# A change to a kernel

A Trainium2 kernel in raw Bass. Each change is traced through the code before it is run; then its result is given, and at the end why.

## The inputs

From the reference program:

~~~python
D_MODEL = 1024
BATCH = 1
SEQ = 256
DEPTH = 4
CHUNK = 64
Q_BLOCK = 128
N_MIXERS = 3
N_FOX = (DEPTH + 2) // 3
N_GLA = (DEPTH + 1) // 3
N_HGRN = DEPTH // 3
EPS = 1e-6
FOX_HEADS = 16
FOX_HEAD_DIM = D_MODEL // FOX_HEADS
FOX_IN = 4 * D_MODEL + FOX_HEADS
GLA_HEADS = 4
GLA_DK = D_MODEL // 2 // GLA_HEADS
GLA_DV = D_MODEL // GLA_HEADS
GLA_RANK = 16
GLA_TAU = 16.0
GLA_IN = 2 * GLA_HEADS * GLA_DK + 2 * D_MODEL + GLA_RANK
HGRN_EXPAND = 128
HGRN_HEADS = D_MODEL // HGRN_EXPAND
HGRN_DV = D_MODEL // HGRN_HEADS
HGRN_IN = 4 * D_MODEL
PEER_HEADS = 8
PEER_NKEYS = 128
PEER_EXPERTS = PEER_NKEYS * PEER_NKEYS
PEER_DQ = 256
PEER_TOPK = 16
PEER_TOKEN_BLOCK = 128
kernel_name = "hybrid_fox_gla_hgrn2_peer_trunk"
_drawn_inputs = setup_inputs
def setup_inputs(seed: int = 0) -> dict:
    key = jax.random.key(seed)
    ks = jax.random.split(key, 24)
    nrm = jax.random.normal
    D = D_MODEL
    f32 = jnp.float32
    return {
        "x": nrm(ks[0], (BATCH, SEQ, D), f32),
        "norm_mix": 1.0 + 0.05 * nrm(ks[1], (DEPTH, D), f32),
        "norm_ffn": 1.0 + 0.05 * nrm(ks[2], (DEPTH, D), f32),
        "fox_w_in": nrm(ks[3], (N_FOX, D, FOX_IN), f32) * D ** -0.5,
        "fox_b_f": 2.0 + 0.5 * nrm(ks[4], (N_FOX, FOX_HEADS), f32),
        "fox_q_gain": 1.0 + 0.05 * nrm(ks[5], (N_FOX, FOX_HEAD_DIM), f32),
        "fox_k_gain": 1.0 + 0.05 * nrm(ks[6], (N_FOX, FOX_HEAD_DIM), f32),
        "fox_w_out": nrm(ks[7], (N_FOX, D, D), f32) * D ** -0.5,
        "gla_w_in": nrm(ks[8], (N_GLA, D, GLA_IN), f32) * D ** -0.5,
        "gla_w_up": nrm(ks[9], (N_GLA, GLA_RANK, GLA_HEADS * GLA_DK), f32) * GLA_RANK ** -0.5,
        "gla_b_alpha": 0.1 * nrm(ks[10], (N_GLA, GLA_HEADS * GLA_DK), f32),
        "gla_out_gain": 1.0 + 0.05 * nrm(ks[11], (N_GLA, GLA_HEADS, GLA_DV), f32),
        "gla_w_out": nrm(ks[12], (N_GLA, D, D), f32) * D ** -0.5,
        "hgrn_w_in": nrm(ks[13], (N_HGRN, D, HGRN_IN), f32) * D ** -0.5,
        "hgrn_lb_logits": 0.5 * nrm(ks[14], (DEPTH, D), f32),
        "hgrn_out_gain": 1.0 + 0.05 * nrm(ks[15], (N_HGRN, HGRN_HEADS, HGRN_DV), f32),
        "hgrn_w_out": nrm(ks[16], (N_HGRN, D, D), f32) * D ** -0.5,
        "peer_w_q": nrm(ks[17], (DEPTH, D, PEER_HEADS * PEER_DQ), f32) * D ** -0.5,
        "peer_sub_keys": nrm(ks[18], (DEPTH, PEER_HEADS, 2, PEER_NKEYS, PEER_DQ // 2), f32) * (PEER_DQ // 2) ** -0.5,
        "peer_u": nrm(ks[19], (DEPTH, PEER_EXPERTS, D), f32) * D ** -0.5,
        "peer_v": nrm(ks[20], (DEPTH, PEER_EXPERTS, D), f32) * (PEER_HEADS * PEER_TOPK) ** -0.5,
    }
def setup_inputs(seed=0):
    import zlib
    import numpy as np
    out = dict(_drawn_inputs(seed))
    spreads = {}
    factors = {'fox_k_gain': 2.739}
    for name, (base, spread) in spreads.items():
        noise = np.random.default_rng([zlib.crc32(name.encode()), seed]).standard_normal(out[name].shape)
        drawn = base * np.exp(spread * noise) if base else spread * noise
        out[name] = __import__('jax').numpy.asarray(drawn.astype(out[name].dtype))
    for name, factor in factors.items():
        out[name] = (out[name] * factor).astype(out[name].dtype)
    return out
~~~

## The kernel

This version passes the check below. Parts that the changes do not touch are left out, as marked.

~~~python
from contextlib import ExitStack
import numpy as np
import concourse.bass as bass
from concourse import mybir
ALU = mybir.AluOpType
ACT = mybir.ActivationFunctionType
F32 = mybir.dt.float32
F32R = mybir.dt.float32r
U32 = mybir.dt.uint32
BF16 = mybir.dt.bfloat16
F16 = mybir.dt.float16
AX = mybir.AxisListType
P = 128
D = 1024
SEQ = 256
TT = SEQ // P
DC = D // P
DEPTH = 4
EPS = 1e-6
NEG = -1e30
FOX_HEADS, FOX_DH = 16, 64
# ... lines 22 to 26 left out
HALF = NCH // 2
# ... lines 28 to 31 left out
RAW, HI, LO = 4, 4, 2
EARLY = range(6)
LATE = range(6, DC)
# ... lines 35 to 40 stand in the diff
PICKS_AT = 60
CAND_BLOCKS = ((0, 2, 16, 0), (2, 5, 8, 32), (5, 16, 2, 56))
NCAND = 78
# ... lines 44 to 47 left out
GROUPS = {"fox": 4, "gla": 3, "hgrn": 4}
SMALL = {"fox": 1, "gla": 1, "hgrn": 0}
POWERS = {"fox": 5, "gla": 4, "hgrn": 4}
HEADS = {"fox": FOX_HEADS, "gla": GLA_HEADS, "hgrn": HGRN_HEADS}
# ... lines 52 to 55 left out
class Plan:
    def __init__(self):
        self.layers = []
        n = ev = tq = gu = fox = pw = 0
        for l, kind in enumerate(KIND):
            L = {"l": l, "kind": kind, "ev": ev, "tq": tq, "gu": gu, "fox": fox, "lin": l - fox, "pw": pw}
            L["small"] = n
# ... lines 63 to 86 left out
GATE_AT = (GROUPS["fox"] - 1) * DC
PIECES = 2 * DC
PRM = {}
# ... lines 90 to 92 left out
    PRM[_name] = _at
# ... lines 94 to 118 left out
def build(nc, stream, x, prm_d, wup_d, sk_d, out):
    N = PLAN.slabs
    with ExitStack() as ctx:
# ... lines 122 to 127 left out
        xhi, xlo = xx[:, :, 0, :], xx[:, :, 1, :]
# ... lines 129 to 150 left out
        ps = ctx.enter_context(nc.psum_tensor("ps", [P, 8, 512], F32))
        s_raw = [sem(f"s_raw{i}") for i in range(RAW)]
        s_hi, s_lo, s_used = sem("s_hi"), sem("s_lo"), sem("s_used")
        s_x, s_prm, s_const = [sem(f"s_x{tt}") for tt in range(TT)], sem("s_prm"), sem("s_const")
        s_tp, s_xhi, s_xlo = sem("s_tp"), sem("s_xhi"), sem("s_xlo")
        s_dg, s_rr, s_xt, s_nhi, s_nlo = sem("s_dg"), sem("s_rr"), sem("s_xt"), sem("s_nhi"), sem("s_nlo")
        s_fin, s_res, s_ssa, s_ss, s_sq = (sem(n) for n in ("s_fin", "s_res", "s_ssa", "s_ss", "s_sq"))
# ... lines 158 to 175 left out
        s_cev = sem("s_cev")
# ... lines 177 to 251 left out
        def log_gate(L, h, tt=None):
# ... lines 253 to 258 left out
        def _(sp):
            for tt in range(TT):
                sp.dma_start(resid[:, tt, :], x[tt * P:(tt + 1) * P, :]).then_inc(s_x[tt], 16)
            for s in range(RAW):
                sp.dma_start(raw[:, s, :], stream[s]).then_inc(s_raw[s], 16)
            def load(n, s):
                sp.wait_ge(s_lo, n - RAW + 1)
                sp.dma_start(raw[:, s, :], stream[bass.ds(n, 1)].rearrange("o p c -> p (o c)")
                             if not isinstance(n, int) else stream[n]).then_inc(s_raw[s], 16)
# ... lines 268 to 278 left out
            def load_half_columns(n0):
                for j in range(DC):
                    n, nh, c = n0 + j, j // 4, 2 * (j % 4)
                    sp.wait_ge(s_lo, n - RAW + 1)
                    sp.dma_start(raw[:, n % RAW, :].rearrange("p (c w) -> p c w", c=2),
                                 stream[n0 + c:n0 + c + 2, :, nh * 512:(nh + 1) * 512].rearrange("c p w -> p c w")
                                 ).then_inc(s_raw[n % RAW], 16)
            def load_values_last(n0):
                for j in range(2 * DC):
                    n = n0 + j
                    sp.wait_ge(s_lo, n - RAW + 1)
                    sp.dma_start(raw[:, n % RAW, :], stream[n0 + (j + DC) % (2 * DC)]).then_inc(s_raw[n % RAW], 16)
            at = RAW
            for L in PLAN.layers:
                if L["kind"] == "fox":
                    n0 = L["in"] + GATE_AT
                    load_run(at, n0)
                    load_half_columns(n0)
                    at = n0 + DC
                else:
                    n0 = L["in"] + (GROUPS[L["kind"]] - 2) * DC
                    load_run(at, n0)
# ... lines 301 to 309 stand in the diff
        def _(pool):
            chain = [0]
# ... lines 312 to 317 left out
            nc.gpsimd.affine_select(out=ident[:], in_=ident[:], compare_op=ALU.not_equal, fill=1.0,
                                    base=0, pattern=[[-1, P]], channel_multiplier=1).then_inc(s_const, 1)
# ... lines 320 to 324 left out
            link(nc.gpsimd.affine_select(out=BIG0[:, 0:P], in_=BIG0[:, 0:P], compare_op=ALU.is_ge, fill=0.0,
                                         base=0, pattern=[[1, P]], channel_multiplier=-1))
            link(nc.gpsimd.tensor_copy(nur[:], BIG0[:, 0:P]))
            link(nc.gpsimd.iota(BIG0[:, P:P + 2 * TOPK], pattern=[[1, TOPK], [0, 2]], base=0, channel_multiplier=0,
                                allow_small_or_imprecise_dtypes=True))
            link(nc.gpsimd.tensor_copy(iap[:].rearrange("p a b -> p (a b)"), BIG0[:, P:P + 2 * TOPK]))
            link(nc.gpsimd.iota(BIG0[:, 0:P], pattern=[[1, P]], base=0, channel_multiplier=0,
# ... lines 332 to 334 left out
            link(nc.gpsimd.affine_select(out=maskb[:], in_=maskb[:], compare_op=ALU.is_ge, fill=NEG,
                                         base=0, pattern=[[-1, P]], channel_multiplier=1))
            nc.gpsimd.memset(sm[:, 59:60], 0.0).then_inc(s_const, 1)
            def keep(ap, pattern, base, cm):
                link(nc.gpsimd.affine_select(out=ap, in_=ap, compare_op=ALU.is_ge, fill=0.0,
                                             base=base, pattern=pattern, channel_multiplier=cm))
            norms = [0]
            def norm_power(out_, in_):
                norms[0] += 1
                pool.wait_ge(s_ss, norms[0])
                nc.gpsimd.tensor_tensor(out_, in_, minus_half.broadcast_to([P, in_.shape[1]]), ALU.pow).then_inc(s_sq, 1)
            def split_first(n0):
                for n in (n0, n0 + 1):
                    if n:
                        pool.wait_ge(s_lo, n)
                    pool.wait_ge(s_hi, n + 1)
                    if n >= LO:
                        pool.wait_ge(s_used, n - LO + 1)
                    nc.gpsimd.tensor_tensor(lo[:, n % LO, :], raw[:, n % RAW, :], hi[:, n % HI, :],
                                            ALU.subtract).then_inc(s_lo, 1)
# ... lines 355 to 364 left out
            def linear_constants():
# ... lines 366 to 385 left out
                    keep(m[:, :, 1, :], blk, h - 1, -1)
                link(nc.gpsimd.affine_select(out=MK[:, 7, :], in_=MK[:, 7, :], compare_op=ALU.not_equal,
# ... lines 388 to 394 stand in the diff
                    pool.dma_start(WUP[0:GLA_RANK + 1, :], wup_d).then_inc(s_wup, 16)
                norm_power(MIX_SCALE, sm[:, 2:4])
# ... lines 397 to 408 left out
                else:
                    for tt in range(TT):
                        pool.wait_ge(s_used, L["out"] - 2 + tt)
# ... lines 412 to 419 left out
        def _(act):
# ... lines 421 to 425 left out
            def round_slab(n, base):
                k = base % RAW
                act.wait_ge(s_raw[k], landed(n, base))
                if not (isinstance(n, int) and n < HI):
                    act.wait_ge(s_used, n - HI + 1)
                nc.scalar.copy(hi[:, base % HI, :], raw[:, k, :]).then_inc(s_hi, 1)
            def landed(n, base):
                return 16 * (n // RAW + 1) if isinstance(n, int) else (n + (RAW - base % RAW)) * (16 // RAW)
            def transposed(tau, gain, chunks=range(DC)):
                for c in chunks:
                    act.wait_ge(s_tp, DC * tau + (c | 1) + 1)
                    nc.scalar.activation(xhi[:, c, :], ps[:, c // 2, (c % 2) * SEQ:(c % 2 + 1) * SEQ], ACT.Copy,
                                         scale=1.0 if gain is None else prm[:, gain + c:gain + c + 1]
                                         ).then_inc(s_xhi, 1)
            def squares(r):
                act.wait_ge(s_res, 4 * r + 4)
# ... lines 442 to 445 left out
            def evacuate(L, g):
# ... lines 447 to 451 left out
                act.wait_ge(s_used, L["in"] + DC * (g + 1))
# ... lines 453 to 459 left out
            def project_in(L):
                G = GROUPS[L["kind"]]
# ... lines 462 to 482 left out
            def evacuate_values(L, tt):
                g = GROUPS[L["kind"]] - 1
                act.wait_ge(s_used, L["in"] + DC * (g + 1))
# ... lines 486 to 489 left out
            def rounded_log_gate(L, h):
                act.wait_ge(s_used, L["in"] + (GROUPS[L["kind"]] - 1) * DC + h + 1)
# ... lines 492 to 543 left out
            def fox(L):
                f = L["fox"]
                b0 = FOX_HEADS * f
                for h in range(FOX_HEADS + 1):
                    if h < FOX_HEADS:
# ... lines 549 to 558 left out
                        if g >= 2:
                            act.wait_ge(s_pv, b0 + g - 1)
                        nc.scalar.copy(PTB[:, g % 2, :], ps[:, 2 + g % 2, 0:3 * P]).then_inc(s_pte, 1)
# ... lines 562 to 568 stand in the diff
            def late_gates(L):
                f = L["fox"]
                act.wait_ge(s_fg, 4 * f + 4)
                v = PR[:, :, 3 * D + 512:4 * D]
                nc.scalar.activation(v, v, ACT.Sigmoid).then_inc(s_fe, 1)
            def linear(L):
                kind, H_ = L["kind"], HEADS[L["kind"]]
                dv = D // H_
                banks = L["banks"]
                U = 2 * H_
                for u in range(U + 2):
                    if u == U + 1:
                        transposed(3 * L["l"] + 1, PRM[kind + "_gain"], EARLY)
                    if u < U:
# ... lines 583 to 586 left out
                        nc.scalar.activation(EB[:, u % 2].rearrange("p l t -> p (l t)"),
                                             ps[:, banks["decays"]:banks["decays"] + 2, :].rearrange("p b c -> p (b c)"),
# ... lines 589 to 593 left out
                        if u == U - 1:
                            round_slab(L["out"] + 1, L["out"] + 1)
                    if u >= 2 and u % 2 == 0:
                        h = u // 2 - 1
                        act.wait_ge(s_gs, L["gu"] + u)
                        nc.scalar.copy(CS[:, h % 2, :], ps[:, banks["cross"], (h % 2) * P:(h % 2 + 1) * P]).then_inc(s_gc, 1)
                    if u >= 2:
# ... lines 601 to 603 left out
                        o = ps[:, banks["values"], (w % 2) * 256:(w % 2) * 256 + dv]
                        nc.scalar.activation(XN[:, tt, h * dv:(h + 1) * dv], o, ACT.Square,
                                             accum_out=sm[:, 8 + w:9 + w])
                        nc.scalar.copy(PR[:, tt, h * dv:(h + 1) * dv], o).then_inc(s_go, 1)
            ab = {"da": 0}
# ... lines 609 to 619 stand in the diff
                else:
                    project_in(L)
                    linear(L)
                gain = None if kind == "fox" else PRM[kind + "_gain"]
                early, late = HALVES if kind == "fox" else (EARLY, LATE)
# ... lines 625 to 628 left out
                round_slab(ahead, ahead)
                transposed(3 * l + 1, gain, late)
                for n in range(ahead + 1, L["wq"] + 2):
                    round_slab(n, n)
                transposed(3 * l + 2, PRM["ffn"] + DC * l)
                for c in range(2 * PH):
                    round_slab(L["wq"] + c + 2, L["wq"] + c + 2)
                    if c == 1:
                        squares(2 * l + 1)
                    if c < SUMMED:
                        act.wait_ge(s_used, L["wq"] + c + 1)
                        nc.scalar.copy(QT[:, c, :], ps[:, QUERY_BANKS[c % 3], SEQ:2 * SEQ]).then_inc(s_qc, 1)
                act.wait_ge(s_used, L["wq"] + 2 * PH)
                nc.scalar.copy(QT[:, SUMMED:2 * PH, :].rearrange("p c t -> p (c t)"),
                               ps[:, QUERY_BANKS[SUMMED % 3], :]).then_inc(s_cev, 1)
                n0 = L["u"]
                for q in range(4):
                    act.wait_ge(s_xt, DC * l + 2 * q + 2)
                    nc.scalar.copy(xhi[:, 2 * q:2 * q + 2, :], XT[:, 2 * q:2 * q + 2, :]).then_inc(s_nhi, 1)
                def u_pair(i, s):
                    act.wait_ge(s_used, i * 4 + (L["u"] + s + 1))
                    nc.scalar.activation(H[:, bass.ds(i * 4 + (s - 1), 2), :].rearrange("p c t -> p (c t)"),
                                         ps[:, 4 + s // 2, :], ACT.Gelu).then_inc(s_cev, 1)
                def u_steps(j0, j1):
                    with act.Fori(j0 // 4, j1 // 4) as i:
                        for s in range(4):
                            round_slab(i * 4 + (n0 + s + 2), n0 + s + 2)
                            if s % 2:
                                u_pair(i, s)
# ... lines 658 to 669 stand in the diff
                def corrections(i, b):
                    act.wait_ge(s_used, i * 4 + (L["u"] + 2 * b + 2))
                    nc.scalar.copy(sum_of(b), ps[:, U_BANKS[2 * b]:U_BANKS[2 * b] + 2, SEQ:2 * SEQ]).then_inc(s_uc, 1)
                def gelu_sums(i, b):
                    act.wait_ge(s_uh, i * 2 + (HALF // 2 * (l - 1) + b + 1))
                    nc.scalar.activation(H[:, bass.ds(i * 4 + 2 * b, 2), :].rearrange("p c t -> p (c t)"),
                                         sum_of(b).rearrange("p c t -> p (c t)"), ACT.Gelu).then_inc(s_cev, 1)
                def sum_step(i, s, first=False):
                    round_slab(i * 4 + (n0 + s + 2), n0 + s + 2)
# ... lines 679 to 693 left out
                n0 = L["v"]
                def round_w(j, s, wait=True):
                    if wait:
                        act.wait_ge(s_used, j + (n0 - 3))
                    nc.scalar.copy(xhi[:, s, :], chunk(j)).then_inc(s_whi, 1)
                for half in range(2):
                    j0 = half * HALF
                    act.wait_ge(s_hm, GL * l + 2 + (half + 1) * GB)
                    for s in range(2):
                        if half == 0:
                            act.wait_ge(s_xfree, 2 * l + s + 1)
                        round_w(j0 + s, s, wait=half == 1)
# ... lines 706 to 708 left out
                    def v_step(i, s, k):
# ... lines 710 to 712 left out
                        if not isinstance(i, int) or i == 0 or s < 2:
                            round_w(k + (j0 + 2), (s + 2) % 4, wait=not (isinstance(i, int) and half == 0 and k < 2))
# ... lines 715 to 718 left out
        def _(dve):
# ... lines 720 to 728 left out
            def split_slab(n, base):
                dve.wait_ge(s_hi, n + 1)
                if not (isinstance(n, int) and n < LO):
                    dve.wait_ge(s_used, n - LO + 1)
                nc.vector.tensor_tensor(lo[:, base % LO, :], raw[:, base % RAW, :], hi[:, base % HI, :],
                                        ALU.subtract).then_inc(s_lo, 1)
            def transposed(tau, gain, chunks=range(DC)):
                for c in chunks:
                    dve.wait_ge(s_xhi, DC * tau + (c | 1) + 1)
                    nc.vector.scalar_tensor_tensor(
                        out=xlo[:, c, :], in0=ps[:, c // 2, (c % 2) * SEQ:(c % 2 + 1) * SEQ],
                        scalar=1.0 if gain is None else prm[:, gain + c:gain + c + 1], in1=xhi[:, c, :],
                        op0=ALU.mult, op1=ALU.subtract).then_inc(s_xlo, 1)
            def mean_squares(out_, in_, n):
                nc.vector.tensor_scalar(out_, in_, 1.0 / n, EPS, ALU.mult, ALU.add).then_inc(s_ss, 1)
# ... lines 744 to 757 stand in the diff
            def scale_diagonals(stage):
                dve.wait_ge(s_sq, ab["rows"])
                scale = {"mix": MIX_SCALE, "ffn": FFN_SCALE}[stage]
# ... lines 761 to 767 left out
            def scaled_chunk(l, c):
                gain = PRM["ffn"] + DC * l + c
# ... lines 770 to 772 left out
            def query_sum(l, c):
                dve.wait_ge(s_qc, SUMMED * l + c + 1)
                nc.vector.tensor_tensor(QT[:, c, :], ps[:, QUERY_BANKS[c % 3], 0:SEQ], QT[:, c, :],
                                        ALU.add).then_inc(s_qs, 1)
            def scaled_low(l, q):
                dve.wait_ge(s_nhi, 4 * l + q + 1)
                w = slice(2 * q, 2 * q + 2)
                nc.vector.tensor_tensor(xlo[:, w, :], XT[:, w, :], xhi[:, w, :], ALU.subtract).then_inc(s_nlo, 1)
            def forget_gates(L):
                bias = prm[0:FOX_HEADS, PRM["bf"] + L["fox"]:PRM["bf"] + L["fox"] + 1]
                dve.wait_ge(s_used, L["small"] + 1)
                scale_rows("mix", 1)
                link(nc.vector.tensor_tensor(LFT[0:16, :], ps[0:16, 0, 0:SEQ], RB["mix"][0:16, :], ALU.mult))
# ... lines 786 to 794 left out
            def norm_qk(L, k):
# ... lines 796 to 818 left out
                if k == 13:
# ... lines 820 to 822 left out
                    nc.vector.tensor_copy(LFD.rearrange("p t (a h) -> p t a h", h=FOX_HEADS), v.unsqueeze(2).broadcast_to(
                        [P, TT, P // FOX_HEADS, FOX_HEADS])).then_inc(s_lfc, 1)
# ... lines 825 to 839 left out
            def fox_core(L):
# ... lines 841 to 850 left out
                def gate_out_of_psum(half):
                    dve.wait_ge(s_used, gate_slab + 4 * (half + 1))
                    for tt in range(TT):
                        nc.vector.tensor_scalar(sig(half)[:, tt, :], ps[:, 6 + tt, :], MIX_SCALE[:, tt:tt + 1],
                                                -87.0 if half == 0 else None, ALU.mult,
                                                *((ALU.max,) if half == 0 else ())).then_inc(s_fg, 1)
# ... lines 857 to 859 left out
                def inverse(q):
                    join()
                    w = sig(0)[:, :, q * P:(q + 1) * P]
                    mark(nc.vector.reciprocal(w, w))
# ... lines 864 to 876 left out
                for h in range(FOX_HEADS + 2):
                    if h < FOX_HEADS:
                        dve.wait_ge(s_s, b0 + h + 1)
                        nc.vector.tensor_reduce(NM[:, h, 0:1], ps[:, h % 2, 0:P], AX.X, ALU.max, negate=True)
                        nc.vector.tensor_reduce(NM[:, h, 1:2], ps[:, h % 2, P:3 * P], AX.X, ALU.max,
                                                negate=True).then_inc(s_mx, 1)
# ... lines 883 to 898 stand in the diff
                transposed(3 * l + 1, None, HALVES[0])
                dve.wait_ge(s_fe, 2 * f + 2)
                gate_heads(8, FOX_HEADS)
                for n in range(L["out"] + 2, L["out"] + 4):
                    split_slab(n, n)
                transposed(3 * l + 1, None, HALVES[1])
            def gla_gates(L, k):
                lg = LG[:, :, 0:512]
                if k == 4:
                    dve.wait_ge(s_used, L["small"] + 1)
                    dve.wait_ge(s_low, 1)
                    scale_rows("mix", 1)
                    nc.vector.tensor_tensor(LOWT[0:GLA_RANK, :], ps[0:GLA_RANK, 0, 0:SEQ], RB["mix"][0:GLA_RANK, :],
# ... lines 912 to 946 left out
            def hgrn_bound_rows():
                dve.wait_ge(s_lbr, 1)
                nc.vector.tensor_copy(LBR.rearrange("p (b c) -> p b c", b=2), ps[:, 0:2, :]).then_inc(s_lbc, 1)
                nc.vector.tensor_scalar(OML.rearrange("p (b c) -> p b c", b=2), ps[:, 0:2, :], -1.0, 1.0,
                                        ALU.mult, ALU.add).then_inc(s_lbc, 1)
                dve.wait_ge(s_lbc, 2)
            def hgrn_gates(L, k):
# ... lines 954 to 959 left out
                if k in (22, 23):
                    tt = k - 22
                    join()
                    nc.vector.tensor_tensor(SCR2[:, tt, :], SCR2[:, tt, :], LBR, ALU.add).then_inc(s_da, 1)
                    ab["da"] += 1
                if k in (24, 25):
                    tt = k - 24
                    dve.wait_ge(s_da, ab["da"])
                    nc.vector.tensor_scalar(PR[:, tt, D:2 * D], SCR2[:, tt, :], -1.0, 1.0,
                                            ALU.mult, ALU.add).then_inc(s_hk, 1)
# ... lines 970 to 979 left out
            def linear_core(L):
                kind, H_ = L["kind"], HEADS[L["kind"]]
                dv = D // H_
                banks = L["banks"]
# ... lines 984 to 998 left out
                for u in range(U + 1):
# ... lines 1000 to 1025 left out
                    if u >= 1:
# ... lines 1027 to 1029 left out
                        half = ps[:, banks["scores"][w % 2]:banks["scores"][w % 2] + 2, :].rearrange("p b (l t) -> p b l t", t=P)
# ... lines 1031 to 1036 left out
                        nc.vector.copy_predicated(slots, picked[:, 0:4, :], half[:, 0]).then_inc(s_gm, 1)
                        dve.wait_ge(s_gs, g + 1)
                        dve.wait_ge(s_gm, g + 1)
                        ins = nc.vector.copy_predicated(slots, picked[:, 4:8, :], half[:, 1])
                        if kind == "gla":
                            link(ins)
                            ins = nc.vector.tensor_tensor(SS[:, w % 2], slots[:, 0:2, :], slots[:, 2:4, :], ALU.add)
                        ins.then_inc(s_gr, 1)
                gain, tau = PRM[kind + "_gain"], 3 * L["l"] + 1
                transposed(tau, gain, EARLY[:2])
                dve.wait_ge(s_go, L["gu"] + U)
                late = mean_squares(sm[:, 24 + UA:24 + U], sm[:, 8 + UA:8 + U], dv)
                transposed(tau, gain, EARLY[2:])
# ... lines 1050 to 1055 stand in the diff
                    mark(nc.vector.max(val[:, c, 0:8], src(c)))
                    spend(ns)
                join()
# ... lines 1059 to 1150 left out
            def split_w(k, n, s):
                dve.wait_ge(s_whi, n)
                nc.vector.tensor_tensor(xlo[:, s, :], chunk(k), xhi[:, s, :], ALU.subtract).then_inc(s_wlo, 1)
            def pairs(v, n):
# ... lines 1155 to 1157 left out
            def key_one_hots(i, half, at):
                dve.wait_ge(s_g, i + (at + 2))
                nc.vector.tensor_tensor(ohg[:, 1].rearrange("p t (a b) -> p t a b", b=2),
                                        pairs(iota16[:, half * HALF:(half + 1) * HALF], HALF),
                                        of_tokens(e2p, i, HALF), ALU.is_equal).then_inc(s_eq, 1)
            def row_one_hots(i):
                nc.vector.tensor_tensor(oh1[:].rearrange("p t (a b) -> p t a b", b=2), pairs(iota16[:], P),
# ... lines 1165 to 1171 left out
            def weigh(i, half, at):
                dve.wait_ge(s_g, i + (at + 3))
                v = H[:, half * HALF:(half + 1) * HALF, bass.ds(i * TB, TB)]
# ... lines 1175 to 1178 left out
            for tt in range(TT):
                dve.wait_ge(s_x[tt], 16)
                nc.vector.memset(sm[:, 60 + tt:61 + tt], 0.0).then_inc(s_res, 2)
            dve.wait_ge(s_prm, 16)
# ... lines 1183 to 1189 stand in the diff
                    nc.vector.memset(LOWT[0:32, :], 1.0).then_inc(s_low, 1)
                dve.wait_ge(s_lo, L["small"] + 2)
                for n in range(L["small"], L["in"] + GATE_AT + 1 if kind == "fox" else L["out"]):
                    k = n - L["in"]
                    if n >= L["small"] + 2:
                        split_slab(n, n)
                    if k == 2:
                        row_means(2 * l)
                    if k == 3 and kind != "hgrn":
                        scale_diagonals("mix")
# ... lines 1200 to 1219 left out
                            low_log_gate(L, 2 * k - 59)
                if kind == "fox":
# ... lines 1222 to 1228 stand in the diff
                dve.wait_ge(s_lo, L["wq"] + 2)
                for n in range(L["wq"] + 2, L["u"]):
                    k = n - L["wq"]
                    split_slab(n, n)
# ... lines 1233 to 1243 left out
                def feed():
                    split_slab(fed[0], fed[0])
# ... lines 1246 to 1278 left out
                for half in range(2):
                    n0 = (L["u"] + HALF, L["v"])[half]
# ... lines 1281 to 1283 left out
                    def sums(n, b):
                        dve.wait_ge(s_uc, n)
                        w = H[:, NCH - 4 + b:NCH - 2 + b, :]
                        nc.vector.tensor_tensor(w, ps[:, U_BANKS[b]:U_BANKS[b] + 2, 0:SEQ], w, ALU.add).then_inc(s_uh, 1)
                    def g_step(i, s, k):
# ... lines 1289 to 1294 left out
                        if half == 1 and first and s == 0:
                            sums(HALF // 2 * (l + 1), 2)
                        if half == 1 and not (isinstance(k, int) and k == HALF - 1):
                            split_w(k + 1, k + (NCH * l + 2), (s + 1) % 4)
                        if s == 1:
                            if first:
                                dve.wait_ge(s_cev, (1 + HALF) * l + 1 + HALF // 2 * (half + 1))
                            weigh(i, half, at)
# ... lines 1303 to 1309 left out
                n0 = L["v"] + HALF
                dve.wait_ge(s_wlo, NCH * l + HALF)
                split_w(HALF, NCH * l + HALF + 1, 0)
                def v_step(i, s, k):
                    if not (isinstance(k, int) and k == HALF - 1):
# ... lines 1315 to 1321 stand in the diff
                nc.tensor.matmul(out_, lh, rh, start=start, stop=False)
                nc.tensor.matmul(out_, lh, rl, start=False, stop=False)
                return nc.tensor.matmul(out_, ll, rh, start=False, stop=stop)
            def row_step(n, base, c, bank, start, stop, tau=None, banks=None, free=()):
                if tau is not None:
                    pe.wait_ge(s_xlo, DC * tau + c + 1)
                pe.wait_ge(s_lo, n + 1)
                for tt in range(TT):
                    t = slice(tt * P, (tt + 1) * P)
                    for nh in range(2):
                        w = slice(nh * 512, (nh + 1) * 512)
                        o = bank + 2 * tt + nh if banks is None else banks[2 * tt + nh]
                        if free:
                            pe.wait_ge(*free[2 * tt + nh])
# ... lines 1336 to 1346 stand in the diff
                    if c in freed:
                        ins.then_inc(s_xfree, 1)
                ins.then_inc(s_used, 1)
            def sum_col_step(n, base, bank, freed=(), tau=None):
                pe.wait_ge(s_lo, n + 1)
                for c in range(DC):
                    if tau is not None:
                        pe.wait_ge(s_xlo, DC * tau + c + 1)
                    w = slice(c * P, (c + 1) * P)
                    nc.tensor.matmul(ps[:, bank, :], hi[:, base % HI, w], xx[:, c, :, :].rearrange("p a t -> p (a t)"),
                                     start=c == 0, stop=False)
                    ins = nc.tensor.matmul(ps[:, bank, 0:SEQ], lo[:, base % LO, w], xhi[:, c, :],
                                           start=False, stop=c == DC - 1)
                    if c in freed:
                        ins.then_inc(s_xfree, 1)
# ... lines 1362 to 1380 stand in the diff
                    ins = tile_transposed(c, tt, resid[:, tt, :])
                    if tt == 1:
                        ins.then_inc(s_tp, 1)
# ... lines 1384 to 1391 left out
            def transposed(chunks, src):
                for c in chunks:
                    for tt in range(TT):
                        ins = tile_transposed(c, tt, src(tt))
                    ins.then_inc(s_tp, 1)
            def project_in(L):
                kind, tau = L["kind"], 3 * L["l"]
                for n in range(L["small"], L["in"]):
                    pe.wait_ge(s_xlo, DC * tau + 2)
                    col_step(n, n, ps[:, 0, 0:SEQ], tau)
                for g in range(GROUPS[kind] - (kind == "fox")):
                    if kind == "fox" and g == 2:
                        pe.wait_ge(s_ct, L["fox"] + 1)
                    if g == 1:
                        pe.wait_ge(s_xlo, DC * (tau + 1))
# ... lines 1407 to 1416 left out
                    for c in range(DC):
# ... lines 1418 to 1426 left out
                        if kind == "hgrn" and n == L["in"]:
                            pe.wait_ge(s_lb, 1)
                            pe.wait_ge(s_xlo, DC * tau + 4)
# ... lines 1430 to 1434 left out
                        if kind == "gla" and n == L["in"] + 4:
                            pe.wait_ge(s_wup, 16)
                            pe.wait_ge(s_low, 2)
                            pe.wait_ge(s_xlo, DC * (tau + 1))
# ... lines 1439 to 1468 left out
            def fox(L):
# ... lines 1470 to 1476 left out
                def gate_piece(p):
                    j, q = divmod(p, 2)
                    n, half, c = gate_slab + j, j // 4, 2 * (j % 4) + q
                    if q == 0:
                        pe.wait_ge(s_lo, n + 1)
                    w = slice(q * 512, (q + 1) * 512)
                    for tt in range(TT):
                        t = slice(tt * P, (tt + 1) * P)
                        if p == 0 and tt == 0:
                            pe.wait_ge(s_ev, L["ev"] + 10)
                        if p == 8:
                            pe.wait_ge(s_fg, 4 * f + tt + 1)
                        ins = product(ps[:, 6 + tt, :], xhi[:, c, t], xlo[:, c, t],
                                      hi[:, n % HI, w], lo[:, n % LO, w], c == 0, c == DC - 1)
                    if q == 1:
                        ins.then_inc(s_used, 1)
                def logits(h):
# ... lines 1494 to 1505 left out
                    nc.tensor.matmul(s0, sel, ct[:, 0:P], start=False, stop=False)
                    nc.tensor.matmul(s1, sel, ct[:], start=False, stop=False)
# ... lines 1508 to 1520 stand in the diff
                            pe.wait_ge(s_tqd, L["tq"] + 3 + h)
                        if h >= 2:
# ... lines 1523 to 1527 left out
                    if h == FOX_HEADS:
# ... lines 1529 to 1543 left out
            def fox_out(L):
                f, tau = L["fox"], 3 * L["l"] + 1
                gates = 4 * f + 3, 4 * f + 4
                heads = FOX_HEADS * (f + 1)
                free = (s_fg, gates[0]), (s_fg, gates[1]), (s_o, heads - 1), (s_o, heads)
                for c in range(DC - 1):
                    if c == 3:
                        pe.wait_ge(s_fm, 2 * f + 2)
                        transposed(HALVES[1], lambda tt: PR[:, tt, 3 * D:4 * D])
                    row_step(L["out"] + c, L["out"] + c, c, None, c == 0, False, tau, FOX_BANKS, free if c == 0 else ())
                pe.wait_ge(s_xlo, DC * (tau + 1))
                last_step(L["out"] + DC - 1, DC - 1, FOX_BANKS, 2 * L["l"] + 1)
            def linear_out(L):
                units = L["gu"] + 2 * HEADS[L["kind"]]
# ... lines 1558 to 1564 stand in the diff
                             free if c == 0 else ())
                pe.wait_ge(s_xlo, DC * (3 * L["l"] + 2))
                last_step(L["out"] + DC - 1, DC - 1, ROW_BANKS, 2 * L["l"] + 1)
# ... lines 1568 to 1590 left out
                        ins = nc.tensor.matmul(ps[:, L["banks"]["decays"] + b, :], log_gate(L, h, tt)[:, part, :],
                                               hi[:, L["masks"][tt], b * 512:(b + 1) * 512],
                                               start=part == 0, stop=part == 1)
                ins.then_inc(s_gd, 1)
            def linear(L):
                kind, H_ = L["kind"], HEADS[L["kind"]]
                dv = D // H_
                G, banks = GROUPS[kind], L["banks"]
# ... lines 1599 to 1648 left out
            def key_scores(L, tt, queries=None):
                for b in range(4):
                    for q in range(4):
                        c = 4 * b + q
                        if queries is not None and c % 2 == 0:
                            if c < SUMMED:
                                pe.wait_ge(s_qs, SUMMED * queries + c + 2)
                            else:
                                pe.wait_ge(s_cev, (1 + HALF) * queries + 1)
# ... lines 1658 to 1671 left out
            for L in PLAN.layers:
# ... lines 1673 to 1680 left out
                c0 = (1 + HALF) * l + 1
                for c in range(2 * PH):
# ... lines 1683 to 1685 left out
                    if c < SUMMED:
                        sum_col_step(n, n, bank, tau=3 * l + 2 if c == 0 else None)
                    else:
                        col_step(n, n, ps[:, bank, (c % 2) * SEQ:(c % 2 + 1) * SEQ])
# ... lines 1690 to 1694 left out
                n0 = L["u"]
                def u_steps(j0, j1):
                    with pe.Fori(j0 // 4, j1 // 4) as i:
                        for s in range(4):
                            if s % 2 == 0:
                                pe.wait_ge(s_cev, i * 2 + (c0 + s // 2 - 1))
                            col_step(i * 4 + (n0 + s), n0 + s, ps[:, 4 + s // 2, (s % 2) * SEQ:(s % 2 + 1) * SEQ])
                def sum_step(i, s, first=False, last=False):
                    if s == 2 and first:
                        pe.wait_ge(s_cev, c0 + HALF // 2)
                    if s % 2 == 0 and not first:
                        pe.wait_ge(s_uh, i * 2 + (HALF // 2 * (l - 1) + s // 2 - 1))
# ... lines 1707 to 1714 stand in the diff
                pe.wait_ge(s_route, TT * (l + 1))
                for w in range(3):
# ... lines 1717 to 1721 left out
                u_steps(PICKS_AT, HALF)
# ... lines 1723 to 1729 left out
                for half in range(2):
                    n0 = L["v"] + half * HALF
# ... lines 1732 to 1740 stand in the diff
def slabs_of_rows(w):
    n = w.shape[1] // D
# ... lines 1743 to 1759 left out
    for L in PLAN.layers:
        l, kind = L["l"], L["kind"]
# ... lines 1762 to 1792 left out
~~~

## The check

Each version is built for the chip and then run in the instruction-level simulator with its race detector on. The run must end, and the outputs must be finite and agree with the reference within bounds. A version can fail by a data race, a semaphore race, a deadlock, NaN or inf, wrong values, a read of memory that it has not written, or a refusal by the build. The simulator fills memory that was never written with NaN and refuses most reads of bytes that still belong to an earlier tile.

## Change 1, to the kernel above

~~~diff
--- before.py
+++ after.py
@@ -35,6 +35,7 @@
 HALVES = (range(4), range(4, DC))
 FOX_BANKS = (6, 7, 4, 5)
 ROW_BANKS = (4, 5, 6, 7)
+V_BANKS = (0, 2, 1, 3)
 SCORES_AT = 24
 ROUTE_SHARE = 1600
 EXP_AT = 56
@@ -301,9 +302,9 @@
                     load_values_last(n0)
                     at = n0 + 2 * DC
             load_run(at, N)
-            for b in range(4):
-                tt, w = b // 2, slice(b % 2 * 512, (b % 2 + 1) * 512)
-                sp.wait_ge(s_res, 4 * (2 * DEPTH) + b + 1)
+            for i in range(4):
+                tt, w = i % 2, slice(i // 2 * 512, (i // 2 + 1) * 512)
+                sp.wait_ge(s_res, 4 * (2 * DEPTH) + i + 1)
                 sp.dma_start(out[tt * P:(tt + 1) * P, w], resid[:, tt, w]).then_inc(s_out, 16)
             sp.wait_ge(s_out, 64)
         @block.gpsimd
@@ -388,7 +389,8 @@
                                              fill=1.0, base=0, pattern=[[-1, P]], channel_multiplier=1))
             for L in PLAN.layers:
                 l, kind = L["l"], L["kind"]
-                split_first(L["small"])
+                if l:
+                    split_first(L["small"])
                 if l:
                     pool.wait_ge(s_wlo, NCH * l)
                 if kind == "gla":
@@ -562,7 +564,7 @@
                     if h % 2 == 0 and h < FOX_HEADS:
                         n = L["in"] + GATE_AT + 3 + h // 2
                         round_slab(n, n)
-                    if h == 7:
+                    if h == 8:
                         act.wait_ge(s_fg, 4 * f + 2)
                         v = PR[:, :, 3 * D:3 * D + 512]
                         nc.scalar.activation(v, v, ACT.Exp, scale=-1.0).then_inc(s_fe, 1)
@@ -609,11 +611,13 @@
             for L in PLAN.layers:
                 l, kind = L["l"], L["kind"]
                 if l == 0:
-                    for n in range(2):
-                        round_slab(n, n)
                     act.wait_ge(s_prm, 16)
                     act.wait_ge(s_const, 2)
-                transposed(3 * l, PRM["mix"] + DC * l)
+                    for n in range(2):
+                        transposed(0, PRM["mix"], HALVES[n])
+                        round_slab(n, n)
+                else:
+                    transposed(3 * l, PRM["mix"] + DC * l)
                 if kind == "fox":
                     project_in_fox(L)
                     fox(L)
@@ -658,12 +662,23 @@
                 def gelu_table():
                     nc.scalar.activation(sm[:, 63:64], ident[:, 0:1], ACT.Gelu)
                 gelu_table()
-                u_steps(0, EXP_AT)
+                u_steps(0, EXP_AT - 4)
+                for j in range(EXP_AT - 4, EXP_AT):
+                    round_slab(n0 + j + 2, n0 + j + 2)
+                    if j == EXP_AT - 1:
+                        round_slab(n0 + j + 3, n0 + j + 3)
+                    if j % 2:
+                        u_pair(j // 4, j % 4)
+                round_slab(n0 + EXP_AT + 3, n0 + EXP_AT + 3)
                 for tt in range(TT):
                     act.wait_ge(s_ge, TT * l + tt + 1)
                     nc.scalar.activation(EXS[tt], BESTS[tt], ACT.Exp, scale=FFN_SCALE[:, tt:tt + 1]).then_inc(s_gn, 1)
                 gelu_table()
-                u_steps(EXP_AT, HALF)
+                for j in range(EXP_AT, HALF):
+                    if j >= EXP_AT + 2:
+                        round_slab(n0 + j + 2, n0 + j + 2)
+                    if j % 2:
+                        u_pair(j // 4, j % 4)
                 act.wait_ge(s_hm, GL * l + 2)
                 def sum_of(b):
                     return H[:, NCH - 4 + 2 * b:NCH - 2 + 2 * b, :]
@@ -744,14 +759,14 @@
                 ab["sq"] += 1
                 return ab["sq"]
             def residual(r, n, banks):
-                for b in range(4):
-                    tt, nh = divmod(b, 2)
-                    if b < 3:
-                        dve.wait_ge(s_fin, 3 * (r - 1) + b + 1)
+                for i in range(4):
+                    nh, tt = divmod(i, 2)
+                    if i < 3:
+                        dve.wait_ge(s_fin, 3 * (r - 1) + i + 1)
                     else:
                         dve.wait_ge(s_used, n)
                     w = resid[:, tt, nh * 512:(nh + 1) * 512]
-                    nc.vector.tensor_tensor(w, ps[:, banks[b], :], w, ALU.add).then_inc(s_res, 1)
+                    nc.vector.tensor_tensor(w, ps[:, banks[2 * tt + nh], :], w, ALU.add).then_inc(s_res, 1)
             def row_means(r):
                 dve.wait_ge(s_ssa, r + 1)
                 ab["rows"] = mean_squares(sm[:, 2:4], sm[:, 0:2], D)
@@ -883,16 +898,18 @@
                     if 1 <= h <= FOX_HEADS:
                         dve.wait_ge(s_exp, b0 + h)
                         mark(nc.vector.reciprocal(RL[:, h - 1, :], RSUM[:, h - 1, :]))
-                    if h in (6, 14):
-                        gate_out_of_psum(h // 14)
-                    if h == 8:
+                    if h == 7:
+                        gate_out_of_psum(0)
+                    if h == 9:
                         one_plus()
-                    if 9 <= h < 13:
-                        inverse(h - 9)
-                    if h == 13:
+                    if 10 <= h < 14:
+                        inverse(h - 10)
+                    if h == 14:
                         gate_heads(0, 8)
                     if h >= 2:
                         head_out(h - 2)
+                    if h == FOX_HEADS:
+                        gate_out_of_psum(1)
                     if h % 2 == 0 and h < 14 or h == 15:
                         n = gate_slab + 2 + (h + 1) // 2 - (h == 15)
                         split_slab(n, n)
@@ -1050,6 +1067,7 @@
                 split_slab(L["out"] + 1, L["out"] + 1)
                 dve.wait_ge(s_sq, late)
                 normed(UA, U)
+                split_slab(L["out"] + 2, L["out"] + 2)
                 transposed(tau, gain, LATE)
             def top16(src, tmp, val, idx, batch, ns, spend):
                 for c in batch:
@@ -1183,7 +1201,12 @@
             dve.wait_ge(s_const, 2)
             for L in PLAN.layers:
                 l, kind = L["l"], L["kind"]
-                transposed(3 * l, PRM["mix"] + DC * l)
+                if l == 0:
+                    for n in range(2):
+                        transposed(0, PRM["mix"], HALVES[n])
+                        split_slab(n, n)
+                else:
+                    transposed(3 * l, PRM["mix"] + DC * l)
                 if kind == "hgrn":
                     ab["ab"] += 2
                 if kind == "gla":
@@ -1222,7 +1245,7 @@
                     fox_core(L)
                 else:
                     linear_core(L)
-                for n in range(L["out"] + (4 if kind == "fox" else 2), L["wq"]):
+                for n in range(L["out"] + (4 if kind == "fox" else 3), L["wq"]):
                     split_slab(n, n)
                 residual(2 * l + 1, L["wq"], FOX_BANKS if kind == "fox" else ROW_BANKS)
                 transposed(3 * l + 2, PRM["ffn"] + DC * l)
@@ -1315,7 +1338,7 @@
                         split_slab(k + (n0 + 1), n0 + s + 1)
                         split_w(k + (HALF + 1), k + (NCH * l + HALF + 2), (s + 1) % 4)
                 steps(dve, HALF, v_step)
-                residual(2 * l + 2, L["end"], range(4))
+                residual(2 * l + 2, L["end"], V_BANKS)
         @block.tensor
         def _(pe):
             def product(out_, lh, ll, rh, rl, start, stop):
@@ -1336,11 +1359,13 @@
                         ins = product(ps[:, o, :], xhi[:, c, t], xlo[:, c, t],
                                       hi[:, base % HI, w], lo[:, base % LO, w], start, stop)
                 ins.then_inc(s_used, 1)
-            def col_step(n, base, out_, tau=None, freed=()):
+            def col_step(n, base, out_, tau=None, freed=(), pairs=None):
                 pe.wait_ge(s_lo, n + 1)
                 for c in range(DC):
                     if tau is not None:
                         pe.wait_ge(s_xlo, DC * tau + c + 1)
+                    if pairs is not None and c % 2 == 0:
+                        pe.wait_ge(s_nlo, pairs + c // 2 + 1)
                     w = slice(c * P, (c + 1) * P)
                     ins = product(out_, hi[:, base % HI, w], lo[:, base % LO, w], xhi[:, c, :], xlo[:, c, :],
                                   c == 0, c == DC - 1)
@@ -1362,19 +1387,15 @@
                 ins.then_inc(s_used, 1)
             def last_step(n, c, banks, r=None):
                 pe.wait_ge(s_lo, n + 1)
-                for b in range(4):
-                    tt, nh = divmod(b, 2)
+                for i in range(4):
+                    nh, tt = divmod(i, 2)
                     t, w = slice(tt * P, (tt + 1) * P), slice(nh * 512, (nh + 1) * 512)
-                    if b == 3 and r is not None:
-                        resid_transposed(r, 0, range(4), 2)
-                    ins = product(ps[:, banks[b], :], xhi[:, c, t], xlo[:, c, t],
+                    ins = product(ps[:, banks[2 * tt + nh], :], xhi[:, c, t], xlo[:, c, t],
                                   hi[:, n % HI, w], lo[:, n % LO, w], False, True)
-                    ins.then_inc(s_fin if b < 3 else s_used, 1)
-                if r is not None:
-                    resid_transposed(r, 1, range(4), 3)
-                    resid_transposed(r, 0, range(4, 6), 3)
-                    resid_transposed(r, 0, range(6, 8), 4)
-                    resid_transposed(r, 1, range(4, 8), 4)
+                    ins.then_inc(s_fin if i < 3 else s_used, 1)
+                for q in range(4) if r is not None else ():
+                    for tt in range(TT):
+                        resid_transposed(r, tt, (2 * q, 2 * q + 1), 2 if q < 2 else 3 if (q, tt) == (2, 0) else 4)
             def resid_transposed(r, tt, chunks, added):
                 pe.wait_ge(s_res, 4 * r + added)
                 for c in chunks:
@@ -1508,13 +1529,12 @@
                     nc.tensor.matmul(diagonal, identb[:], maskb[:].unsqueeze(1).broadcast_to([P, 2, P]),
                                      start=False, stop=True).then_inc(s_s, 1)
                 gate_piece(0)
-                gate_piece(1)
                 logits(0)
                 for h in range(FOX_HEADS + 1):
                     if h + 1 < FOX_HEADS:
                         logits(h + 1)
-                    if h + 2 < PIECES:
-                        gate_piece(h + 2)
+                    if h + 1 < PIECES:
+                        gate_piece(h + 1)
                     if h < FOX_HEADS:
                         pe.wait_ge(s_exp, b0 + h + 1)
                         if h < 2:
@@ -1558,7 +1578,7 @@
                 free = {"gla": ((s_gr, units), (s_gr, units), (s_gc, units // 2), (s_go, units)),
                         "hgrn": ((s_gx, units), (s_gx, units), (s_gr, units), (s_gr, units))}[L["kind"]]
                 for c in range(DC - 1):
-                    if c == 1:
+                    if c == 2:
                         pe.wait_ge(s_xh, 2 * L["lin"] + 2)
                         transposed(LATE, lambda tt: XN[:, tt, :])
                     row_step(L["out"] + c, L["out"] + c, c, BANKS[0], c == 0, False, 3 * L["l"] + 1, None,
@@ -1707,8 +1727,12 @@
                     sum_col_step(i * 4 + (n0 + s), n0 + s, U_BANKS[s], (0, 1) if last and s == 3 else ())
                     if s == 0:
                         g_product(i, 2 * GB * l - GB, GL * l - GB)
-                pe.wait_ge(s_nlo, 4 * (l + 1))
-                u_steps(0, SCORES_AT)
+                for j in range(4):
+                    if j == 2:
+                        pe.wait_ge(s_cev, c0)
+                    col_step(n0 + j, n0 + j, ps[:, 4 + j // 2, (j % 2) * SEQ:(j % 2 + 1) * SEQ],
+                             pairs=4 * l if j == 0 else None)
+                u_steps(4, SCORES_AT)
                 pe.wait_ge(s_rt, 3 * (TT * l + 1))
                 key_scores(L, 1)
                 u_steps(SCORES_AT, PICKS_AT)
@@ -1732,9 +1756,9 @@
                     def v_step(i, s, k):
                         pe.wait_ge(s_wlo, k + (NCH * l + half * HALF + 1))
                         if half == 1 and isinstance(k, int) and k == HALF - 1:
-                            last_step(k + n0, s, range(4), 2 * l + 2 if l < DEPTH - 1 else None)
+                            last_step(k + n0, s, V_BANKS, 2 * l + 2 if l < DEPTH - 1 else None)
                             return
-                        row_step(k + n0, n0 + s, s, 0, isinstance(k, int) and half == 0 and k == 0, False)
+                        row_step(k + n0, n0 + s, s, None, isinstance(k, int) and half == 0 and k == 0, False, None, V_BANKS)
                         if half == 0 and s == 0:
                             g_product(i, 2 * GB * l + GB, GL * l + GB)
                     steps(pe, HALF, v_step, first=half == 0)
~~~

### Trace

1. Inventory, in diff order.
- `V_BANKS = (0, 2, 1, 3)` is new, a PSUM bank order.
- SP output loop: the order of the four `resid` quarters; `s_res`.
- Pool: `split_first` is skipped for layer 0; `lo` slots 0 and 1, `s_lo`.
- ACT fox: the Exp on PR moves from h 7 to h 8; `s_fg`, `s_fe`.
- ACT layer 0: `transposed` halves alternate with slabs 0 and 1.
- ACT u steps: steps 52 to 63 are unrolled, and slabs n0+58 and n0+59 are rounded before the `s_ge` waits.
- DVE `residual`: order nh outer, tt inner.
- DVE fox: gate steps move by one head, the second evacuation to h 16.
- DVE linear: `split_slab(out+2)` precedes LATE, and the later range starts at 3.
- DVE layer 0: splits slabs 0 and 1 itself.
- Last residual takes `V_BANKS`.
- PE: `col_step(pairs=)`, `last_step`, gate pieces one head later, LATE transposes at c 2, first four u steps unrolled, v rows on `V_BANKS`.

2. Residual order. In `last_step`, i=0..3 gives (tt,nh) = (0,0), (1,0), (0,1), (1,1), on `banks[2 * tt + nh]`. `residual` uses the same `divmod` and the same index. Its waits `3 * (r - 1) + i + 1` match the three `s_fin` increments, and i=3 waits on `s_used`. The SP loop has tt=i%2 and half=i//2, the same sequence. `s_res` starts at 4 (two increments of 2), so before residual r it is 4r, and the final waits 33 to 36 match quarter by quarter.

3. Do the resid transposes read finished data? q=0,1 are columns 0 to 511 of both tokens halves, written after two adds: `added` 2. q=2, tt=0 needs (0,1), the third add: 3. The rest need 4. Chunks come as 2q, 2q+1 with tt=1 last, so `s_tp` counts in chunk order, as ACT's `(c | 1) + 1` expects.

4. Do those transposes overwrite unread PSUM? After the v phase the accumulators sit in banks 0 to 3 and the transposes write bank c//2 = q. `V_BANKS[2*tt+nh]` gives i=0→0, 1→1, 2→2, 3→3. Banks 0 and 1 are read by adds 1 and 2, bank 2 by add 3, bank 3 by add 4; each q waits for just that. For the mixer, accumulators are in 4 to 7 and the transposes in 0 to 3; `pe.wait_ge(s_xlo, DC * (tau + 1))` before `last_step` says the old contents of 0 to 3 were read. `row_step(..., None, start, False, None, V_BANKS)` puts None in `bank` and tau and the tuple in `banks`, so each quarter accumulates in the same bank throughout.

5. Could ACT overwrite `xhi` while the last product still reads it? The transposes now all follow the four products on PE, and the Trainium skill (tensor engine page) says matmuls complete in program order, so `s_tp` comes later than those reads.

6. Layer 0 start. ACT: xhi 0-3, hi 0, xhi 4-7, hi 1. DVE: xlo 0-3 (waits `s_xhi` 2, 4), lo 0 (`s_hi` 1), xlo 4-7, lo 1 (`s_hi` 2). `s_tp` comes from PE's input transposes; no printed ACT or DVE step here needs a later step of the other. Slabs 0 and 1 are below LO and HI, so no `s_used` wait is needed. `s_lo` reaches 2 from DVE alone; the retained `dve.wait_ge(s_lo, L["small"] + 2)` is met. Pool adds nothing for slabs 0 and 1 in layer 0, so there is no double count. The subtraction is an ordinary VectorE operation on SBUF. ACT and DVE both wait `s_const` 2 and `s_prm` 16 first.

7. Fox gate pieces. Piece p is now issued at PE iteration p-1. Piece 7 at h=6 completes `gate_slab+4`; DVE evacuates at h=7; piece 8, at PE h=7, waits `s_fg`. Can DVE reach it? DVE h=7 needs logits(7) (PE h=6), exp of head 6, and piece 7: all ahead of piece 8 on PE. Evacuation precedes `head_out(5)`, so it closes.

8. Does the DVE split now wait on something behind it? At even h, `split_slab(gate_slab+2+h/2)` waits `s_used` gate_slab+1+h/2, hence piece h+1, issued at PE iteration h after logits(h+1). At h=0 that is piece 1 after logits(1); at h=6, piece 7; at h=8, piece 9; at h=12, piece 13; at h=15, piece 15, issued at h=14. Before it, PE finishes PV of head h-2, which needs ACT's PTB copy at ACT iteration h-1; that follows exp(h-1), whose `s_mx` DVE gave at the top of h-1. Piece h+1 reads slab gate_slab+h/2, split two visits earlier. ACT's `round_slab(gate_slab+3+h/2)` needs piece h-1, from PE h-2. No loop closes on the printed waits; those in `logits` are left out.

9. Gate chain. ACT h=8 waits `s_fg` 4f+2, from DVE h=7, then raises `s_fe`; DVE uses it in `one_plus` at h=9, inverses at 10 to 13, `gate_heads(0, 8)` at 14, where `head_out` has reached head 11. The second evacuation at h=16 waits for piece 15 (PE h=14); `late_gates` waits `s_fg` 4f+4 and `fox_out` has banks 6 and 7 behind `gates`. The PE block at h 16 is left out.

10. Linear. DVE's early split of out+2 waits `s_used` out+1, which is `row_step` c=0. That needs xlo chunk 0 and `s_lo` out+1. PE c=1 needs chunk 1 and slab out+1, split before. At c=2 PE waits `s_xh`, raised by `normed(UA, U)` ahead of the split. `round_slab` for out+2 is on ACT, which otherwise only waits for `s_tp` of LATE, and PE issues those transposes without slab out+2. Either ACT order therefore ends, though `ahead` is left out. Splits stay in order: out+1, out+2, then 3.

11. ACT u steps (taking HALF=64). Fori covers 0..51, rounding to n0+53. Steps 52..55 round 54..57, then 58; 59 follows; from j=58 rounding resumes at 60. Each slab is rounded once. Does rounding 59 before `s_ge` create a cycle? It needs `s_used` n0+56, and `raw` needs `s_lo` n0+56. `u_pair(13, 3)` already waited for `s_used` n0+56, and PE's step 55 cannot run without `s_lo` n0+56. Slab 58 needs step 54, whose bank wait is gelu pair 25, already issued. Nothing new is demanded of DVE.

12. PE first u steps. `pairs=4 * l` waits `s_nlo` 4l+1..4l+4 before chunks 0, 2, 4, 6; `scaled_low` writes pair q only after `s_nhi`, so both operands are covered. Step 2 waits `s_cev` c0, as the old s=2 did. The old s=0 wait was c0-1 = 65l, the earlier layers' total, met long before. Bank 4 can now be opened at `s_nlo` 4l+1: ACT issues its query copies ahead of the `s_nhi` copies, and the DVE query sums are required by `key_scores` through `s_qs`; the exact place of those calls is left out. `u_steps(4, SCORES_AT)` starts at i=1 with wait c0+1, the first pair.

13. Weighing. The residual bank permutation is consistent across all four users, and the moved waits all point backwards in the other engine's order. The riskiest access is the transpose into banks 0 to 3 behind the v residual; `2 if q < 2 else 3 if (q, tt) == (2, 0) else 4` closes it. The remaining doubt lies in left-out waits around the query banks and the fox tail. The printed lines forecast a pass.

Verdict before the run: it passes the check (chance of passing: 83 in 100).

### Result

The version passed the check.

## Why change 1 passed

A near version deadlocked:

~~~text
DeadlockException: Deadlock detected!
simulate(): machine quiescent with 41 timeline(s) still parked — deadlock:
  core 0 I-13298: parked on SemWait { wait: SyncWait { sync_type: semaphore, id: 105, ant_name: Some("s_lo"), wait_mode: sem_ge_imm, wait_value: Some(341), wait_reg: None }, receive_overhead_ns: 29 }
  core 0 I-1893: p
~~~

From that version to this one:

~~~diff
--- before.py
+++ after.py
@@ -1068,4 +1068,5 @@
                 dve.wait_ge(s_sq, late)
                 normed(UA, U)
+                split_slab(L["out"] + 2, L["out"] + 2)
                 transposed(tau, gain, LATE)
             def top16(src, tmp, val, idx, batch, ns, spend):
@@ -1245,5 +1246,5 @@
                 else:
                     linear_core(L)
-                for n in range(L["out"] + (4 if kind == "fox" else 2), L["wq"]):
+                for n in range(L["out"] + (4 if kind == "fox" else 3), L["wq"]):
                     split_slab(n, n)
                 residual(2 * l + 1, L["wq"], FOX_BANKS if kind == "fox" else ROW_BANKS)
@@ -1578,5 +1579,5 @@
                         "hgrn": ((s_gx, units), (s_gx, units), (s_gr, units), (s_gr, units))}[L["kind"]]
                 for c in range(DC - 1):
-                    if c == 3:
+                    if c == 2:
                         pe.wait_ge(s_xh, 2 * L["lin"] + 2)
                         transposed(LATE, lambda tt: XN[:, tt, :])
~~~

The fragile place is the linear mixer's output phase. DVE's `transposed(tau, gain, LATE)` waits on `s_xhi`. ACT raises that only after `s_tp`, which PE raises in `transposed(LATE, lambda tt: XN[:, tt, :])`. Those transposes must therefore not sit behind a slab that DVE splits only after LATE.

In the near version PE issued them under `if c == 3:`, after the row step for c = 2, which waits `s_lo` out+3. DVE split out+2 only after LATE. So PE waited for the split, DVE for ACT, and ACT for PE. The message's `s_lo` at 341 fits out+2 = 340; that this is PE's c = 2 wait is likely, since the message does not name the engine.

Now `if c == 2:` puts the transposes behind slabs out and out+1 only, and out+1 is split before LATE. The early `split_slab(L["out"] + 2, L["out"] + 2)` waits for `s_used` out+1, which the c = 0 row step raises, and for ACT's rounding, which does not need LATE split. By the printed order either edit alone would cut the cycle (not run). The rule comes from the code: a wait must not sit ahead, in its own queue, of the work that leads to its increment.

The kernel before the change was protected by `if c == 1:`.

On a chip. No chip run of this version is shown, and a pass in the simulator leaves that open.

The trace in hindsight. The forecast was right. Step 10 decided it: "PE issues those transposes without slab out+2" is the property the near version lacked. The step did not say that placing them at c = 3 without the early split closes the cycle, and step 13 named the transposes into banks 0 to 3 as the riskiest access instead. No step that bears on the result is found false; step 3's "The rest need 4" overstates q=3, tt=0, whose data are ready after the third add, and its wait of 4 is needed only for bank 3 after the v residual. Step 10 rested on left-out lines for `normed`, which is taken to raise `s_xh`, and for `ahead`. Steps 8, 9 and 12 also left open the waits in `logits`, the block at h 16 and the place of the query sums. The pass settles those doubts for the simulator.

To carry over. When transposes on PE are moved later among row steps, check that every slab those earlier row steps need is split before DVE waits on the transposes' results.
